# A change to a kernel

A Trainium2 kernel in Tile. Each change is traced through the code before it is run; then its result is given, and at the end why.

## The inputs

From the reference program:

~~~python
D_MODEL = 2048
BATCH = 1
SEQ = 256
DEPTH = 1
CHUNK = 64
EPS = 1e-6
A_HEAD_DIM = 64
A_WIDTH = D_MODEL // 2
A_HEADS = A_WIDTH // A_HEAD_DIM
A_LEFT_CHUNKS = 8
A_BAND = (A_LEFT_CHUNKS + 1) * CHUNK
MAX_REL = 128
N_REL = 2 * MAX_REL + 1
B_WIDTH = D_MODEL - A_WIDTH
B_GROUPS = 8
B_GROUP_DIM = B_WIDTH // B_GROUPS
B_BLOCK = 128
IN_WIDTH = 3 * A_WIDTH + 2 * B_WIDTH
D_FF = 5504
N_MOD = 9
kernel_name = "hybrid_chunk_attn_gmlp_macaron_block"
_first_inputs = setup_inputs
_narrow_inputs = setup_inputs
~~~

The reference program's inputs, by name, type and shape:

~~~text
x: float32 [1, 256, 2048]
c: float32 [1, 2048]
w_ada: float32 [1, 2048, 18432]
b_ada: float32 [1, 18432]
ffn1_pre_g: float32 [1, 2048]
ffn1_post_g: float32 [1, 2048]
ffn1_w_gu: float32 [1, 2048, 11008]
ffn1_w_down: float32 [1, 5504, 2048]
mix_pre_g: float32 [1, 2048]
mix_post_g: float32 [1, 2048]
w_in: float32 [1, 2048, 5120]
rel_bias: float32 [1, 16, 257]
ln_v_g: float32 [1, 1024]
ln_v_b: float32 [1, 1024]
w_s: float32 [1, 8, 128, 128]
b_s: float32 [1, 8, 128]
g_out_a: float32 [1, 1024]
g_out_b: float32 [1, 1024]
w_out: float32 [1, 2048, 2048]
ffn2_pre_g: float32 [1, 2048]
ffn2_post_g: float32 [1, 2048]
ffn2_w_gu: float32 [1, 2048, 11008]
ffn2_w_down: float32 [1, 5504, 2048]
~~~

## The kernel

This version passes the check below. Parts that the changes do not touch are left out, as marked.

~~~python
import math
from contextlib import ExitStack
import numpy as np
import concourse.bass as bass
import concourse.tile as tile
from concourse import mybir
from concourse.masks import make_identity
from concourse._compat import with_exitstack
F32 = mybir.dt.float32
F32R = mybir.dt.float32r
AF = mybir.ActivationFunctionType
ALU = mybir.AluOpType
AX = mybir.AxisListType
P = 128
D = 2048
KT = D // P
S = 256
NT = S // P
FF = 5504
AW = 1024
# ... lines 21 to 23 left out
CH = 512
CHUNKS = [(c, min(CH, FF - c)) for c in range(0, FF, CH)]
# ... lines 26 to 30 left out
V_GA, V_GB, V_BS = 96, 104, 112
V_N = 120
SH, SC, GT = (0, 3, 6), (1, 4, 7), (2, 5, 8)
@with_exitstack
def block_kernel(ctx: ExitStack, tc: tile.TileContext, a: dict, out: bass.AP):
    nc = tc.nc
    PSUM = bass.MemoryType.PSUM
    const = ctx.enter_context(tc.tile_pool(name="const", bufs=1))
    yp = ctx.enter_context(tc.tile_pool(name="yp", bufs=1))
    hp = ctx.enter_context(tc.tile_pool(name="hp", bufs=1))
    wraw = ctx.enter_context(tc.tile_pool(name="wraw", bufs=3))
    wsp = ctx.enter_context(tc.tile_pool(name="wsp", bufs=4))
    adap = ctx.enter_context(tc.tile_pool(name="adap", bufs=2))
    sm = ctx.enter_context(tc.tile_pool(name="sm", bufs=4))
    pmm = ctx.enter_context(tc.tile_pool(name="pmm", bufs=6, space=PSUM))
    ptr = ctx.enter_context(tc.tile_pool(name="ptr", bufs=2, space=PSUM))
    uid = [0]
    def nm(s):
        uid[0] += 1
        return f"{s}_{uid[0]}"
    dr = ctx.enter_context(tc.tile_pool(name="dr", bufs=1, space=bass.MemoryType.DRAM))
    x_dram = dr.tile([S, D], F32, tag="x1", name="x1")
    xs = ExitStack()
    xp = xs.enter_context(tc.tile_pool(name="xp1", bufs=1))
    def load_x(xp, src):
        res = [xp.tile([P, D], F32, tag=f"x{t}", name=nm(f"x{t}")) for t in range(NT)]
        for t in range(NT):
# ... lines 58 to 78 stand in the diff
        nc.tensor.matmul(ps, ah, wl, start=False, stop=False)
        nc.tensor.matmul(ps, al, wh, start=False, stop=stop)
    def load(src, off, n):
# ... lines 82 to 91 stand in the diff
    def rstd(ssq, n, width):
        tot = ssq
        if n > 1:
            tot = sm.tile([P, 1], F32, tag="tot", name=nm("tot"))
            nc.vector.tensor_reduce(tot, ssq, axis=AX.X, op=ALU.add)
        ms = sm.tile([P, 1], F32, tag="ms", name=nm("ms"))
        nc.vector.tensor_scalar(ms, tot, 1.0 / width, EPS, op0=ALU.mult, op1=ALU.add)
        r = sm.tile([P, 1], F32, tag="r", name=nm("r"), bufs=8)
        nc.gpsimd.tensor_tensor(r, ms, mhalf, op=ALU.pow)
        return r
    ada_queue = []
    def ada_block(m, kt):
        st = adap.tile([P, D], F32, tag="ada", name=nm("ada"))
        i = m * KT + kt
        nc.sync.dma_start(st, a["w_ada"][i * P:(i + 1) * P, :])
        nc.vector.tensor_tensor_reduce(
            out=st, in0=st, in1=c_bc, scale=1.0, scalar=bada[:, i:i + 1],
            op0=ALU.mult, op1=ALU.add, accum_out=mod[:, i:i + 1],
        )
    def gain(i, k0, k1):
        nc.vector.scalar_tensor_tensor(
            out=gmul[:, i * KT + k0:i * KT + k1], in0=mod[:, SC[i] * KT + k0:SC[i] * KT + k1],
            scalar=1.0, in1=vec[:, V_PRE[i] + k0:V_PRE[i] + k1], op0=ALU.add, op1=ALU.mult,
        )
    tick_acc = [0.0, 0.0]
    def tick():
        tick_acc[0] += tick_acc[1]
        while tick_acc[0] >= 1.0:
            tick_acc[0] -= 1.0
            if ada_queue:
                ada_block(*ada_queue.pop(0))
    def flush_ada():
        while ada_queue:
            ada_block(*ada_queue.pop(0))
    def gate(i, factor, gp):
        col = sm.tile([P, KT], F32, tag="gcol", name=nm("gcol"), bufs=1)
        nc.vector.scalar_tensor_tensor(
# ... lines 129 to 142 stand in the diff
                hp.tile([P, KT, S], F32R, tag="hlo", name=nm("hlo")))
    def split_act(h32, hi, lo):
        nc.scalar.copy(hi, h32)
        nc.vector.tensor_tensor(lo, h32, hi.bitcast(F32), op=ALU.subtract)
    def pre(i, x, t, ssq, h):
        hi, lo = h
        r = rstd(ssq, 4, D)
# ... lines 150 to 156 stand in the diff
            h32 = sm.tile([P, 4, P], F32, tag="h32", name=nm("h32"), bufs=2)
            for q in range(4):
                kt = 4 * j + q
                g1 = gmul[:, i * KT + kt:i * KT + kt + 1]
                s1 = mod[:, SH[i] * KT + kt:SH[i] * KT + kt + 1]
                if q % 2:
                    nc.scalar.activation(h32[:, q, :], ps[:, q, :], AF.Identity, bias=s1, scale=g1)
# ... lines 164 to 216 stand in the diff
                ah = ap_.tile([P, 4, P], F32R, tag=f"ah{t}", name=nm("ah"), bufs=2)
# ... lines 218 to 231 stand in the diff
                    k1 = min(nk, k0 + 2)
                    wh, wl = split(raw[:, k0 * CH:k1 * CH])
# ... lines 234 to 313 stand in the diff
        gain(0, kt, kt + 1)
        h32 = sm.tile([P, S], F32, tag="h32", name=nm("h32"), bufs=2)
# ... lines 316 to 340 stand in the diff
        ps = [[pmm.tile([P, CH], F32, tag="mm", name=nm("pj")) for _ in range(NT)] for _ in range(2)]
        for kt in range(0, KT, 2):
            raw = load(a["w_in"], win_off[0], 2048)
            win_off[0] += P * 2048
            tick()
            for q in range(2):
                wh, wl = split(raw[:, 1024 * q:1024 * (q + 1)])
                for b in range(2):
                    mv = (wh[:, b * CH:(b + 1) * CH], wl[:, b * CH:(b + 1) * CH])
                    for t in range(NT):
                        ts = slice(t * P, (t + 1) * P)
                        mm3(ps[b][t], (h[0][:, kt + q, ts], h[1][:, kt + q, ts]), mv, kt + q == 0, kt + q == KT - 1)
        return ps
    uv = [yp.tile([P, 2, AW], F32, tag=f"y{t}", name=nm("uv")) for t in range(NT)]
    with tc.tile_pool(name="bp", bufs=1) as bp:
        wst = bp.tile([P, GROUPS, P], F32, tag="wst", name="wst")
        nc.sync.dma_start(wst, a["w_s"])
        nc.gpsimd.memset(wst[64:128, :, 0:64], 0.0)
        lng = bp.tile([P, AW], F32, tag="lng", name="lng")
        nc.sync.dma_start(lng, a["ln_v_g"].partition_broadcast(P))
        lnb = bp.tile([P, AW], F32, tag="lnb", name="lnb")
        nc.sync.dma_start(lnb, a["ln_v_b"].partition_broadcast(P))
        ps = in_pair()
        for t in range(NT):
            v = uv[t][:, 1, :]
            for b in range(2):
                nc.scalar.activation(v[:, b * CH:(b + 1) * CH], ps[b][t], AF.Gelu)
            st = sm.tile([P, 2, 6], F32, tag="bst", name=nm("bst"), bufs=2)
            for b in range(2):
                nc.vector.bn_stats(st[:, b, :], v[:, b * CH:(b + 1) * CH])
            mv = sm.tile([P, 2], F32, tag="bmv", name=nm("bmv"), bufs=2)
            nc.vector.bn_aggr(mv, st)
            ve = sm.tile([P, 1], F32, tag="ms", name=nm("ve"))
            nc.vector.tensor_scalar(ve, mv[:, 1:2], EPS, None, op0=ALU.add)
            r = sm.tile([P, 1], F32, tag="r", name=nm("r"), bufs=8)
            nc.gpsimd.tensor_tensor(r, ve, mhalf, op=ALU.pow)
            nc.vector.tensor_scalar(v, v, mv[:, 0:1], r, op0=ALU.subtract, op1=ALU.mult)
            nc.vector.tensor_tensor(v, v, lng, op=ALU.mult)
            nc.vector.tensor_tensor(v, v, lnb, op=ALU.add)
        ps = in_pair()
        bsq = []
        for t in range(NT):
            u, v = uv[t][:, 0, :], uv[t][:, 1, :]
            for b in range(2):
                nc.scalar.activation(u[:, b * CH:(b + 1) * CH], ps[b][t], AF.Gelu)
            for j in range(2):
                zp = ptr.tile([P, 4, P], F32, tag="tr", name=nm("zp"))
                for q in range(4):
                    gi = 4 * j + q
                    nc.tensor.matmul(zp[:, q, :], wst[:, gi, :], v[:, gi * P:(gi + 1) * P], start=True, stop=True)
                for q in range(4):
                    gi = 4 * j + q
                    us = u[:, gi * P:(gi + 1) * P]
                    nc.vector.scalar_tensor_tensor(out=us, in0=zp[:, q, :], scalar=bt[:, gi:gi + 1], in1=us, op0=ALU.add, op1=ALU.mult)
# ... lines 395 to 400 stand in the diff
            nc.gpsimd.memset(kz[i][64:128, :, 0, :].bitcast(F32), 0.0)
            nc.gpsimd.memset(kz[i][0:64, :, 1, :].bitcast(F32), 0.0)
        oa = [at.tile([P, AW], F32, tag=f"oa{t}", name=f"oa{t}") for t in range(NT)]
        def load_bias(h0):
            bias = at.tile([P, 2, S], F32, tag="bias", name=nm("bias"), bufs=2)
            nc.sync.dma_start(bias, a["rel"][:, h0:h0 + 2, :])
            nc.gpsimd.memset(bias[0:64, :, S - 64:S], MASKED)
            return bias
        def qk_rows(ps, which, t, qt):
            row = at.tile([P, CH], F32, tag="row", name=nm("row"), bufs=2)
            ts = slice(t * P, (t + 1) * P)
            if which == 0:
                nc.scalar.mul(row, ps, 1.0 / math.sqrt(HD))
            else:
                nc.scalar.copy(row, ps)
            tp = ptr.tile([P, 4, P], F32, tag="tr", name=nm("qkt"))
            for q in range(4):
                nc.tensor.transpose(tp[:, q, :], row[:, q * P:(q + 1) * P], ident)
            if which == 0:
                nc.scalar.copy(qt[0][:, :, ts], tp)
                nc.vector.tensor_tensor(qt[1][:, :, ts], tp, qt[0][:, :, ts].bitcast(F32), op=ALU.subtract)
            else:
                for j in range(2):
                    ps_ = slice(64 * j, 64 * j + 64)
                    nc.scalar.copy(kz[0][ps_, :, j, ts], tp[ps_])
                    nc.vector.tensor_tensor(kz[1][ps_, :, j, ts], tp[ps_], kz[0][ps_, :, j, ts].bitcast(F32), op=ALU.subtract)
        def attend(gi, qt, vrow):
            for pr in range(4):
                bias = load_bias(gi * 8 + 2 * pr)
                for t in range(NT):
                    nk = P * (t + 1)
                    ts = slice(t * P, (t + 1) * P)
                    sp = pmm.tile([P, 2, S], F32, tag="mm", name=nm("sp"))
                    mm3(sp[:, :, :nk], (qt[0][:, pr, ts], qt[1][:, pr, ts]),
                        (kz[0][:, pr, :, :nk], kz[1][:, pr, :, :nk]), True, True)
                    sb = at.tile([P, 2, S], F32, tag="sb", name=nm("sb"), bufs=3)
                    mx = sm.tile([P, 2], F32, tag="mx", name=nm("mx"))
                    sumx = sm.tile([P, 2], F32, tag="sumx", name=nm("sumx"))
                    for j in range(2):
                        nc.vector.tensor_tensor_reduce(
                            out=sb[:, j, :nk], in0=sp[:, j, :nk], in1=bias[:, j, S - nk:S],
                            scale=-1.0, scalar=HUGE, op0=ALU.add, op1=ALU.min, accum_out=mx[:, j:j + 1],
                        )
                        nc.scalar.activation(sb[:, j, :nk], sb[:, j, :nk], AF.Exp, bias=mx[:, j:j + 1], scale=-1.0,
                                             accum_out=sumx[:, j:j + 1])
                    rs = sm.tile([P, 2], F32, tag="rs", name=nm("rs"))
                    nc.vector.reciprocal(rs, sumx)
                    pt = ptr.tile([P, 4, P], F32, tag="tr", name=nm("pt"))
                    nb = t + 1
                    for j in range(2):
                        for b in range(nb):
                            nc.tensor.transpose(pt[:, j * nb + b, :], sb[:, j, b * P:(b + 1) * P], ident)
                    pts = at.tile([P, 4, P], F32, tag="pts", name=nm("pts"), bufs=2)
                    nc.scalar.copy(pts[:, :2 * nb, :], pt[:, :2 * nb, :])
                    po = ptr.tile([P, 2, HD], F32, tag="tr", name=nm("po"))
                    for j in range(2):
                        hc = (2 * pr + j) * HD
                        for b in range(nb):
                            nc.tensor.matmul(po[:, j, :], pts[:, j * nb + b, :], vrow[b][:, hc:hc + HD],
                                             start=b == 0, stop=b == nb - 1)
                    for j in range(2):
                        hc = gi * CH + (2 * pr + j) * HD
                        nc.vector.tensor_scalar(oa[t][:, hc:hc + HD], po[:, j, :], rs[:, j:j + 1], None, op0=ALU.mult)
        def new_qt():
            return [at.tile([P, 4, S], F32R, tag=f"qt{i}", name=nm("qt")) for i in range(2)]
        def v_rows(ps):
            res = []
            for t in range(NT):
                vr = at.tile([P, CH], F32, tag=f"vr{t}", name=nm("vr"), bufs=2)
                nc.scalar.copy(vr, ps[t])
                res.append(vr)
            return res
# ... lines 473 to 475 left out
            qk_rows(pa[0][t], 0, t, qt)
        for t in range(NT):
            qk_rows(pa[1][t], 1, t, None)
        pb = in_pair()
        vr = [v_rows(pb[i]) for i in range(2)]
        attend(0, qt, vr[0])
        pc = in_pair()
        qt = new_qt()
        for t in range(NT):
            qk_rows(pc[0][t], 0, t, qt)
        for t in range(NT):
            qk_rows(pc[1][t], 1, t, None)
        m = new_h()
        def merge(rows, k0, vcol):
            for t in range(NT):
                ts = slice(t * P, (t + 1) * P)
                for j in range(2):
                    tp = ptr.tile([P, 4, P], F32, tag="tr", name=nm("mt"))
                    for q in range(4):
                        nc.tensor.transpose(tp[:, q, :], rows[t][:, (4 * j + q) * P:(4 * j + q + 1) * P], ident)
                    h32 = sm.tile([P, 4, P], F32, tag="h32", name=nm("h32"), bufs=2)
                    nc.vector.tensor_tensor(h32, tp, vec[:, vcol + 4 * j:vcol + 4 * j + 4].unsqueeze(2).to_broadcast([P, 4, P]), op=ALU.mult)
                    ks = slice(k0 + 4 * j, k0 + 4 * j + 4)
                    split_act(h32, m[0][:, ks, ts], m[1][:, ks, ts])
        merge([uv[t][:, 0, :] for t in range(NT)], 8, V_GB)
        rb = [rstd(bsq[t], 1, AW) for t in range(NT)]
# ... lines 502 to 529 stand in the diff
            for j in range(2):
                junk = sm.tile([P, CH], F32, tag="xn", name=nm("junk"), bufs=2)
                nc.scalar.activation(junk, oa[t][:, j * CH:(j + 1) * CH], AF.Square, accum_out=sq[:, j:j + 1])
# ... lines 533 to 579 stand in the diff
def _down(w):
# ... lines 581 to 587 stand in the diff
    return [np.stack([v[k + q, :, c, :] for q in range(2) for c in pr], axis=1)
            for pr in pairs for k in range(ks[0], ks[1], 2)]
def _cols(v):
    return np.asarray(v).reshape(-1, P).T
def kernel(**inputs):
    import concourse.bacc as _bacc
    import concourse.tile as _tile
    from concourse import mybir as _mybir
    from concourse.bass_utils import run_bass_kernel_spmd as _run
    w = {k: np.asarray(v) for k, v in inputs.items()}
    dist = np.clip(P + np.arange(P)[:, None] - np.arange(S)[None, :], -MAX_REL, MAX_REL) + MAX_REL
    arrays = {
        "x": w["x"][0],
        "c": w["c"][0],
        "w_ada": w["w_ada"][0].T,
        "b_ada": _cols(w["b_ada"][0]),
# ... lines 604 to 610 stand in the diff
        "ln_v_g": w["ln_v_g"][0],
# ... lines 612 to 618 stand in the diff
    feeds, args = {}, {}
    for name, v in arrays.items():
        v = np.ascontiguousarray(v)
        feeds[f"in_{name}_dram"] = v
        args[name] = nc.dram_tensor(f"in_{name}_dram", v.shape, _mybir.dt.from_np(v.dtype), kind="ExternalInput").ap()
    out = nc.dram_tensor("out_0_dram", (S, D), _mybir.dt.float32, kind="ExternalOutput").ap()
    with _tile.TileContext(nc) as tc:
        block_kernel(tc, args, out)
    r = _run(nc, [feeds], core_ids=[0])
    return r.results[0]["out_0_dram"].reshape(1, S, D)
~~~

## The check

Each version is built for the chip and then run in the instruction-level simulator with its race detector on. The run must end, and the outputs must be finite and agree with the reference within bounds. A version can fail by a data race, a semaphore race, a deadlock, NaN or inf, wrong values, a read of memory that it has not written, or a refusal by the build. The simulator fills memory that was never written with NaN and refuses most reads of bytes that still belong to an earlier tile. Tile gives a tile its slot at its first write; tiles of one tag take their slots in the order in which the code first writes them, while other ready work may be reordered; a deadlock over slots is found when the kernel is built. The race detector takes semaphore waits and drains, with what follows from them, as order. Queue order serves between TensorE's matmuls and transposes, except in the row-tile case below; on another engine it does not order a compute instruction's write after an earlier compute instruction's read, whatever the distance. It also counts as data races, when nothing orders them, two engines on one PSUM bank and 32-partition quadrant, reads included; two matmuls from different row tiles of one tiling mode into one bank and quadrant; and two Pool instructions in which different Q7 cores both read or both write the same 16 partitions, the cores being counted from each operand's start partition. A wait on an engine's compute instruction covers its earlier compute instructions. Most reads of SBUF or PSUM bytes last written under another tensor's name are refused, padding included.

## Change 1, to the kernel above

~~~diff
--- before.py
+++ after.py
@@ -58,21 +58,25 @@
             nc.sync.dma_start(res[t], src[t * P:(t + 1) * P, :])
         return res
     x = load_x(xp, a["x"])
+    c_row = yp.tile([P, D], F32, tag="y1", name="c_row")
+    nc.sync.dma_start(c_row[0:1, :], a["c"].unsqueeze(0))
     c_bc = const.tile([P, D], F32, tag="c_bc", name="c_bc")
-    nc.sync.dma_start(c_bc, a["c"].partition_broadcast(P))
     vec = const.tile([P, V_N], F32, tag="vec", name="vec")
     nc.sync.dma_start(vec, a["vec"])
     bada = const.tile([P, 9 * KT], F32, tag="bada", name="bada")
     nc.sync.dma_start(bada, a["b_ada"])
     ident = const.tile([P, P], F32, tag="ident", name="ident")
     make_identity(nc, ident)
-    ones = const.tile([P, P], F32, tag="ones", name="ones")
+    ones = sm.tile([KT, P], F32, tag="xn", name="ones", bufs=2)
     nc.gpsimd.memset(ones, 1.0)
     mhalf = const.tile([P, 1], F32, tag="mhalf", name="mhalf")
     nc.gpsimd.memset(mhalf, -0.5)
     mod = const.tile([P, 9 * KT], F32, tag="mod", name="mod")
     gmul = const.tile([P, 3 * KT], F32, tag="gmul", name="gmul")
-    nc.scalar.activation(c_bc, c_bc, AF.Silu)
+    for j in range(4):
+        ps = pmm.tile([P, CH], F32, tag="mm", name=nm("cps"))
+        nc.tensor.matmul(ps, ones[0:1, :], c_row[0:1, j * CH:(j + 1) * CH], start=True, stop=True)
+        nc.scalar.activation(c_bc[:, j * CH:(j + 1) * CH], ps, AF.Silu)
     def mm3(ps, st, mv, start, stop):
         (ah, al), (wh, wl) = st, mv
         nc.tensor.matmul(ps, ah, wh, start=start, stop=False)
@@ -82,10 +86,18 @@
         raw = wraw.tile([P, 2048], F32, tag="raw", name=nm("raw"))
         nc.sync.dma_start(raw[:, :n], src[off:off + P * n].rearrange("(p n) -> p n", p=P))
         return raw
+    slots = {"n": 0, "extra": None}
+    def slot(dt=F32R):
+        pool = wsp
+        if slots["extra"] is not None:
+            if slots["n"] % 7 >= 4:
+                pool = slots["extra"]
+            slots["n"] += 1
+        return (pool.tile([P, 1024], dt, tag="hi", name=nm("hi")),
+                pool.tile([P, 1024], dt, tag="lo", name=nm("lo")))
     def split(raw):
         n = raw.shape[1]
-        hi = wsp.tile([P, 1024], F32R, tag="hi", name=nm("hi"))
-        lo = wsp.tile([P, 1024], F32R, tag="lo", name=nm("lo"))
+        hi, lo = slot()
         nc.scalar.copy(hi[:, :n], raw)
         nc.vector.tensor_tensor(lo[:, :n], raw, hi[:, :n].bitcast(F32), op=ALU.subtract)
         return hi, lo
@@ -129,14 +141,14 @@
             out=col, in0=mod[:, GT[i] * KT:(GT[i] + 1) * KT], scalar=factor,
             in1=vec[:, V_POST[i]:V_POST[i] + KT], op0=ALU.mult, op1=ALU.mult,
         )
+        ps = ptr.tile([KT, P], F32, tag="tr", name=nm("gps"))
+        nc.tensor.transpose(ps, col, ident)
+        row = sm.tile([KT, P], F32, tag="xn", name=nm("grow"), bufs=2)
+        nc.scalar.copy(row, ps)
+        gd = dr.tile([KT, P], F32, tag=f"gd{i}", name=nm("gd"))
+        nc.sync.dma_start(gd, row)
         g = gp.tile([P, D], F32, tag="gate", name=nm("gate"))
-        for j in range(4):
-            dg = sm.tile([P, 4, P], F32, tag="dg", name=nm("dg"), bufs=1)
-            for q in range(4):
-                nc.vector.tensor_scalar(dg[:, q, :], ident, col[:, 4 * j + q:4 * j + q + 1], None, op0=ALU.mult)
-            ps = ptr.tile([P, CH], F32, tag="tr", name=nm("gps"))
-            nc.tensor.matmul(ps, ones, dg.rearrange("p q n -> p (q n)"), start=True, stop=True)
-            nc.scalar.copy(g[:, j * CH:(j + 1) * CH], ps)
+        nc.sync.dma_start(g, gd[:, :].rearrange("k p -> (k p)").partition_broadcast(P))
         return g
     def new_h():
         return (hp.tile([P, KT, S], F32R, tag="hhi", name=nm("hhi")),
@@ -150,7 +162,7 @@
         ts = slice(t * P, (t + 1) * P)
         for j in range(4):
             xn = sm.tile([P, CH], F32, tag="xn", name=nm("xn"), bufs=2)
-            nc.scalar.mul(xn, x[t][:, j * CH:(j + 1) * CH], r)
+            nc.vector.tensor_scalar(xn, x[t][:, j * CH:(j + 1) * CH], r, None, op0=ALU.mult)
             ps = ptr.tile([P, 4, P], F32, tag="tr", name=nm("xtp"))
             for q in range(4):
                 nc.tensor.transpose(ps[:, q, :], xn[:, q * P:(q + 1) * P], ident)
@@ -164,53 +176,79 @@
                 else:
                     nc.vector.tensor_scalar(h32[:, q, :], ps[:, q, :], g1, s1, op0=ALU.mult, op1=ALU.add)
             split_act(h32, hi[:, 4 * j:4 * j + 4, ts], lo[:, 4 * j:4 * j + 4, ts])
-    def post(x, t, y, ysq, g):
-        r = rstd(ysq, 4, D)
+    def y_done(t, n, y, ysq, g):
+        ns = slice(n * CH, (n + 1) * CH)
+        junk = sm.tile([P, CH], F32, tag="xn", name=nm("junk"), bufs=2)
+        nc.scalar.activation(junk, y[t][:, ns], AF.Square, accum_out=ysq[t][:, n:n + 1])
+        nc.vector.tensor_tensor(y[t][:, ns], y[t][:, ns], g[:, ns], op=ALU.mult)
+    def new_ysq():
+        return [sm.tile([P, 4], F32, tag="ysq", name=nm("ysq"), bufs=2) for _ in range(NT)]
+    def post(x, t, y, ysq):
+        r = rstd(ysq[t], 4, D)
         xsq = sm.tile([P, 4], F32, tag="xsq", name=nm("xsq"), bufs=2)
         for j in range(4):
             js = slice(j * CH, (j + 1) * CH)
-            nc.vector.scalar_tensor_tensor(out=y[:, js], in0=y[:, js], scalar=r, in1=g[:, js], op0=ALU.mult, op1=ALU.mult)
-            nc.vector.tensor_tensor(x[t][:, js], x[t][:, js], y[:, js], op=ALU.add)
-            nc.scalar.activation(y[:, js], x[t][:, js], AF.Square, accum_out=xsq[:, j:j + 1])
+            nc.vector.scalar_tensor_tensor(out=x[t][:, js], in0=y[t][:, js], scalar=r, in1=x[t][:, js], op0=ALU.mult, op1=ALU.add)
+            junk = sm.tile([P, CH], F32, tag="xn", name=nm("junk"), bufs=2)
+            nc.scalar.activation(junk, x[t][:, js], AF.Square, accum_out=xsq[:, j:j + 1])
         return xsq
-    def ffn(i, wgu, wdn, h, first, ap_):
+    def ffn(wgu, wdn, h, ap_, plan, rate, gate_of, finish):
         hi, lo = h
-        y = [yp.tile([P, D], F32, tag=f"y{t}", name=nm(f"y{t}")) for t in range(NT)] if not first else None
-        off = [0, 0]
-        state = {}
+        ps_of, acc, act_of, stat = {}, {}, {}, {}
         def hst(kt, t):
             return hi[:, kt, t * P:(t + 1) * P], lo[:, kt, t * P:(t + 1) * P]
-        def start(c):
-            w = CHUNKS[c][1]
-            state[c] = [[pmm.tile([P, CH], F32, tag="mm", name=nm("gu")) for _ in range(NT)] for _ in range(2)]
-        def steps(c, k0, k1):
-            w = CHUNKS[c][1]
-            for kt in range(k0, k1, 2):
-                raw = load(wgu, off[0], 4 * w)
-                off[0] += P * 4 * w
-                tick()
-                for q in range(2):
-                    wh, wl = split(raw[:, 2 * q * w:2 * (q + 1) * w])
-                    for b in range(2):
-                        mv = (wh[:, b * w:(b + 1) * w], wl[:, b * w:(b + 1) * w])
-                        for t in range(NT):
-                            mm3(state[c][b][t][:, :w], hst(kt + q, t), mv, kt + q == 0, kt + q == KT - 1)
+        def banks(n_tr=0):
+            res = [pmm.tile([P, CH], F32, tag="mm", name=nm("gu")) for _ in range(4 - n_tr)]
+            res += [ptr.tile([P, CH], F32, tag="tr", name=nm("gu")) for _ in range(n_tr)]
+            return [[res[2 * b + t] for t in range(NT)] for b in range(2)]
+        def visit(c, p, start, stop, bank_outer=False):
+            off, w = CHUNKS[c]
+            raw = load(wgu, 2 * D * off + p * P * 4 * w, 4 * w)
+            tick()
+            sp = [split(raw[:, 2 * q * w:2 * (q + 1) * w]) for q in range(2)]
+            todo = [(q, b, t) for q in range(2) for b in range(2) for t in range(NT)]
+            if bank_outer:
+                todo.sort(key=lambda v: (v[1], v[2], v[0]))
+            for q, b, t in todo:
+                mv = (sp[q][0][:, b * w:(b + 1) * w], sp[q][1][:, b * w:(b + 1) * w])
+                mm3(ps_of[c][b][t][:, :w], hst(2 * p + q, t), mv, start and q == 0, stop and q == 1)
+        def spill(c):
+            if c not in acc:
+                if c == [d for d, _ in plan if d != plan[0][0]][-1]:
+                    tl = yp.tile([P, D], F32, tag="y0", name=nm("acc"))
+                    acc[c] = [[tl[:, (2 * b + t) * CH:(2 * b + t + 1) * CH] for t in range(NT)] for b in range(2)]
+                else:
+                    pr = (slots["hold"].tile([P, 1024], F32, tag="hi", name=nm("acc")),
+                          slots["hold"].tile([P, 1024], F32, tag="lo", name=nm("acc")))
+                    acc[c] = [[pr[b][:, t * CH:(t + 1) * CH] for t in range(NT)] for b in range(2)]
+                for b in range(2):
+                    for t in range(NT):
+                        nc.scalar.copy(acc[c][b][t], ps_of[c][b][t])
+            else:
+                for b in range(2):
+                    for t in range(NT):
+                        nc.vector.tensor_tensor(acc[c][b][t], acc[c][b][t], ps_of[c][b][t], op=ALU.add)
+            del ps_of[c]
         def act(c):
             w = CHUNKS[c][1]
             res = []
             for t in range(NT):
-                g_ps, u_ps = state[c][0][t], state[c][1][t]
-                av = ap_.tile([P, CH], F32, tag="av", name=nm("av"), bufs=4)
-                nc.scalar.activation(av[:, :w], g_ps[:, :w], AF.Silu)
-                nc.vector.tensor_tensor(av[:, :w], av[:, :w], u_ps[:, :w], op=ALU.mult)
+                gu = [ps_of[c][b][t][:, :w] for b in range(2)]
+                if c in acc:
+                    for b in range(2):
+                        nc.vector.tensor_tensor(acc[c][b][t], acc[c][b][t], gu[b], op=ALU.add)
+                    gu = [acc[c][b][t] for b in range(2)]
+                av = ap_.tile([P, CH], F32, tag="av", name=nm("av"), bufs=2)
+                nc.scalar.activation(av[:, :w], gu[0], AF.Silu)
+                nc.vector.tensor_tensor(av[:, :w], av[:, :w], gu[1], op=ALU.mult)
                 res.append(av)
-            state[c] = res
+            act_of[c] = res
+            del ps_of[c]
         def trans(c):
-            w = CHUNKS[c][1]
-            nk = w // P
-            res = []
+            nk = CHUNKS[c][1] // P
+            stat[c] = []
             for t in range(NT):
-                av = state[c][t]
+                av = act_of[c][t]
                 ps = ptr.tile([P, 4, P], F32, tag="tr", name=nm("atp"))
                 for q in range(nk):
                     nc.tensor.transpose(ps[:, q, :], av[:, q * P:(q + 1) * P], ident)
@@ -218,14 +256,16 @@
                 al = ap_.tile([P, 4, P], F32R, tag=f"al{t}", name=nm("al"), bufs=2)
                 nc.scalar.copy(ah[:, :nk, :], ps[:, :nk, :])
                 nc.vector.tensor_tensor(al[:, :nk, :], ps[:, :nk, :], ah[:, :nk, :].bitcast(F32), op=ALU.subtract)
-                res.append((ah, al))
-            state[c] = res
-        def down(c, y, last=False):
-            nk = CHUNKS[c][1] // P
-            ysq = [sm.tile([P, 4], F32, tag="ysq", name=nm("ysq"), bufs=2) for _ in range(NT)] if last else None
+                stat[c].append((ah, al))
+        y = []
+        def down(c):
+            off, w = CHUNKS[c]
+            nk = w // P
+            fresh = not y
+            if fresh:
+                y.extend(yp.tile([P, D], F32, tag=f"y{t}", name=nm(f"y{t}")) for t in range(NT))
             for n in range(4):
-                raw = load(wdn, off[1], nk * CH)
-                off[1] += P * nk * CH
+                raw = load(wdn, D * off + n * P * nk * CH, nk * CH)
                 tick()
                 ps = [pmm.tile([P, CH], F32, tag="mm", name=nm("dn")) for _ in range(NT)]
                 for k0 in range(0, nk, 2):
@@ -234,80 +274,124 @@
                     for t in range(NT):
                         for k in range(k0, k1):
                             s = slice((k - k0) * CH, (k - k0 + 1) * CH)
-                            st = (state[c][t][0][:, k, :], state[c][t][1][:, k, :])
+                            st = (stat[c][t][0][:, k, :], stat[c][t][1][:, k, :])
                             mm3(ps[t], st, (wh[:, s], wl[:, s]), k == 0, k == nk - 1)
                 ns = slice(n * CH, (n + 1) * CH)
                 for t in range(NT):
-                    if c == 0:
+                    if fresh:
                         nc.scalar.copy(y[t][:, ns], ps[t])
                     else:
                         nc.vector.tensor_tensor(y[t][:, ns], y[t][:, ns], ps[t], op=ALU.add)
-                    if last:
-                        junk = sm.tile([P, CH], F32, tag="xn", name=nm("junk"), bufs=2)
-                        nc.scalar.activation(junk, y[t][:, ns], AF.Square, accum_out=ysq[t][:, n:n + 1])
-            return ysq
+        def down_last(c, g):
+            off, w = CHUNKS[c]
+            nk = w // P
+            ysq = new_ysq()
+            blocks = []
+            for i in range(nk):
+                raw = load(wdn, D * off + i * P * 2048, 2048)
+                tick()
+                for q in range(2):
+                    wh, wl = split(raw[:, q * 1024:(q + 1) * 1024])
+                    blocks += [(wh[:, :CH], wl[:, :CH]), (wh[:, CH:], wl[:, CH:])]
+            def mm(t, n):
+                ps = pmm.tile([P, CH], F32, tag="mm", name=nm("dn"))
+                for k in range(nk):
+                    mm3(ps, (stat[c][t][0][:, k, :], stat[c][t][1][:, k, :]), blocks[n * nk + k], k == 0, k == nk - 1)
+                return ps
+            def evac(t, n, ps):
+                ns = slice(n * CH, (n + 1) * CH)
+                nc.vector.tensor_tensor(y[t][:, ns], y[t][:, ns], ps, op=ALU.add)
+                y_done(t, n, y, ysq, g)
+            for n in range(4):
+                evac(0, n, mm(0, n))
+            late = [mm(1, n) for n in range(4)]
+            finish(0, y, ysq)
+            for n in range(4):
+                evac(1, n, late[n])
+            finish(1, y, ysq)
         C = len(CHUNKS)
-        if first:
-            for k in range(KT):
-                first(k)
-                if k == 0:
-                    banks = [pmm.tile([P, CH], F32, tag="mm", name=nm("gu0")) for _ in range(6)]
-                    banks += [ptr.tile([P, CH], F32, tag="tr", name=nm("gu0")) for _ in range(2)]
-                    for c in range(2):
-                        state[c] = [[banks[4 * c + 2 * b + t] for t in range(NT)] for b in range(2)]
-                raw = load(wgu, off[0], 4 * CH)
-                off[0] += P * 4 * CH
-                for c in range(2):
-                    wh, wl = split(raw[:, c * 1024:(c + 1) * 1024])
-                    for b in range(2):
-                        mv = (wh[:, b * CH:(b + 1) * CH], wl[:, b * CH:(b + 1) * CH])
-                        for t in range(NT):
-                            mm3(state[c][b][t], hst(k, t), mv, k == 0, k == KT - 1)
-            y = [yp.tile([P, D], F32, tag=f"y{t}", name=nm(f"y{t}")) for t in range(NT)]
-            act(1)
-            act(0)
-            start(2)
-            steps(2, 0, 4)
-            trans(0)
-            steps(2, 4, 8)
-            trans(1)
-            down(0, y)
-            steps(2, 8, KT)
-            act(2)
-            down(1, y)
-            nxt = 3
+        todo, ready = [], []
+        if plan:
+            kts, credit = 0, 0.0
+            held = plan[0][0]
+            for v, (c, p) in enumerate(plan):
+                while kts < 2 * p + 2:
+                    first(kts)
+                    kts += 1
+                fresh = c not in ps_of
+                if fresh:
+                    for o in [o for o in ps_of if o != held]:
+                        spill(o)
+                    ps_of[c] = banks(0 if c == held else 2)
+                rest = plan[v + 1:]
+                nxt = [d for d, _ in rest if d != held]
+                stop = c not in [d for d, _ in rest] or (c != held and nxt and nxt[0] != c)
+                visit(c, p, fresh, bool(stop), bank_outer=True)
+                credit += 0.4
+                while credit >= 1.0:
+                    credit -= 1.0
+                    if kts < KT:
+                        first(kts)
+                        kts += 1
+                if p == KT // 2 - 1:
+                    if ready:
+                        trans(ready[-1])
+                    act(c)
+                    ready.append(c)
+            for o in list(ps_of):
+                spill(o)
+            todo = [c for c in sorted(acc, reverse=True) if c not in ready]
+            started = todo + ready
+            todo += [c for c in range(C) if c not in started]
         else:
-            start(0)
-            steps(0, 0, KT)
-            act(0)
-            nxt = 1
-        for c in range(nxt, C):
-            start(c)
-            steps(c, 0, KT // 2)
-            trans(c - 1)
-            steps(c, KT // 2, KT)
+            todo = list(range(C))
+        tick_acc[1] = rate
+        for c in todo:
+            if plan and c not in acc and slots["extra"] is None:
+                slots["extra"] = slots["hold"]
+            p0 = max(p for d, p in plan if d == c) + 1 if c in acc else 0
+            pm, pe = (p0 + KT // 2) // 2, KT // 2
+            ps_of[c] = banks()
+            for p in range(p0, pe):
+                if p == pm:
+                    for r in ready:
+                        if r not in stat:
+                            trans(r)
+                visit(c, p, p == p0, p == pe - 1)
             act(c)
-            if c < C - 1:
-                down(c - 1, y)
-        down(C - 2, y)
-        trans(C - 1)
-        return y, down(C - 1, y, last=True)
+            if c == todo[-1]:
+                g = gate_of()
+            for r in ready:
+                down(r)
+            ready = [c]
+        trans(ready[0])
+        down_last(ready[0], g)
     h = new_h()
-    gs = ExitStack()
-    gp = gs.enter_context(tc.tile_pool(name="gp0", bufs=1))
-    xnT = [yp.tile([P, 8, S], F32, tag=f"y{t}", name=nm("xnT")) for t in range(2)]
+    pts = []
     for t in range(NT):
-        xsq = sm.tile([P, 1], F32, tag="xsq0", name=nm("xsq0"), bufs=2)
-        junk = gp.tile([P, D], F32, tag="gate", name=nm("junk"))
-        nc.scalar.activation(junk, x[t], AF.Square, accum_out=xsq)
-        r = rstd(xsq, 1, D)
+        xsq = sm.tile([P, 4], F32, tag="xsq", name=nm("xsq0"), bufs=2)
+        for j in range(4):
+            junk = sm.tile([P, CH], F32, tag="h32", name=nm("junk"), bufs=2)
+            nc.scalar.activation(junk, x[t][:, j * CH:(j + 1) * CH], AF.Square, accum_out=xsq[:, j:j + 1])
+        r = rstd(xsq, 4, D)
         for j in range(4):
             xn = sm.tile([P, CH], F32, tag="xn", name=nm("xn"), bufs=2)
-            nc.scalar.mul(xn, x[t][:, j * CH:(j + 1) * CH], r)
-            ps = ptr.tile([P, 4, P], F32, tag="tr", name=nm("xtp"))
+            nc.vector.tensor_scalar(xn, x[t][:, j * CH:(j + 1) * CH], r, None, op0=ALU.mult)
+            if len(pts) < 6:
+                ps = pmm.tile([P, 4, P], F32, tag="mm", name=nm("xtp"))
+            else:
+                ps = ptr.tile([P, 4, P], F32, tag="tr", name=nm("xtp"))
             for q in range(4):
                 nc.tensor.transpose(ps[:, q, :], xn[:, q * P:(q + 1) * P], ident)
-            nc.scalar.copy(xnT[j // 2][:, 4 * (j % 2):4 * (j % 2) + 4, t * P:(t + 1) * P], ps)
+            pts.append(ps)
+    xnT = [xp.tile([P, 8, S], F32, tag=f"x{i}", name=nm("xnT")) for i in range(2)]
+    for j in range(4):
+        for t in range(NT):
+            dst = xnT[j // 2][:, 4 * (j % 2):4 * (j % 2) + 4, t * P:(t + 1) * P]
+            if t:
+                nc.scalar.copy(dst, pts[4 * t + j])
+            else:
+                nc.vector.tensor_copy(dst, pts[4 * t + j])
     def first(kt):
         ada_block(SC[0], kt)
         ada_block(SH[0], kt)
@@ -316,25 +400,29 @@
         nc.scalar.activation(h32, xnT[kt // 8][:, kt % 8, :], AF.Identity,
                              bias=mod[:, SH[0] * KT + kt:SH[0] * KT + kt + 1], scale=gmul[:, kt:kt + 1])
         split_act(h32, h[0][:, kt, :], h[1][:, kt, :])
-    gs.close()
-    ada_queue += [(GT[0], k) for k in range(KT)]
-    ada_queue += [(m, k) for m in (SC[1], SH[1], SC[2]) for k in range(KT)]
-    tick_acc[1] = 64 / (10 * 12)
-    with tc.tile_pool(name="ap1", bufs=2) as ap_:
-        y, ysq = ffn(0, a["w_gu1"], a["w_dn1"], h, first, ap_)
-    flush_ada()
-    gain(1, 0, KT)
-    gain(2, 0, KT)
-    h = new_h()
-    with tc.tile_pool(name="gp1", bufs=1) as gp:
-        g = gate(0, 0.5, gp)
-        for t in range(NT):
-            xsq = post(x, t, y[t], ysq[t], g)
-            pre(1, x, t, xsq, h)
-            nc.sync.dma_start(x_dram[t * P:(t + 1) * P, :], x[t])
-    xs.close()
-    ada_queue += [(m, k) for m in (GT[1], SH[2]) for k in range(KT)]
-    tick_acc[1] = 0.7
+    PLAN = ([(0, 0), (1, 0), (2, 0), (3, 0), (4, 0)]
+            + [(4, 1), (0, 1), (3, 1), (2, 1), (1, 1)]
+            + [(1, 2), (0, 2), (0, 3), (1, 3), (2, 2), (2, 3), (3, 2), (3, 3), (4, 2), (4, 3)]
+            + [(4, 4), (0, 4), (4, 5), (0, 5), (4, 6), (0, 6), (4, 7), (0, 7)])
+    wx = ExitStack()
+    slots["hold"] = wx.enter_context(tc.tile_pool(name="wx1", bufs=3))
+    h2, x1 = [], []
+    with tc.tile_pool(name="ap1", bufs=2) as ap_, tc.tile_pool(name="gp1", bufs=1) as gp:
+        def gate1():
+            flush_ada()
+            gain(1, 0, KT)
+            x1.extend(load_x(xp, a["x"]))
+            return gate(0, 0.5, gp)
+        def finish1(t, y, ysq):
+            if not h2:
+                h2.extend(new_h())
+            pre(1, x1, t, post(x1, t, y, ysq), h2)
+            nc.sync.dma_start(x_dram[t * P:(t + 1) * P, :], x1[t])
+        ada_queue += [(m, k) for m in (GT[0], SC[1], SH[1]) for k in range(KT)]
+        ffn(a["w_gu1"], a["w_dn1"], h, ap_, PLAN, 0.6, gate1, finish1)
+    h = h2
+    ada_queue += [(m, k) for m in (SC[2], SH[2], GT[1]) for k in range(KT)]
+    tick_acc[1] = 1.0
     bt = vec[:, V_BS:V_BS + GROUPS]
     win_off = [0]
     def in_pair():
@@ -395,6 +483,9 @@
             sq = sm.tile([P, 1], F32, tag="bsq", name=nm("bsq"), bufs=2)
             nc.scalar.activation(v, u, AF.Square, accum_out=sq)
             bsq.append(sq)
+    slots["extra"] = None
+    wx.close()
+    xs.close()
     with tc.tile_pool(name="at", bufs=1) as at:
         kz = [at.tile([P, 4, 2, S], F32R, tag=f"kz{i}", name=f"kz{i}") for i in range(2)]
         for i in range(2):
@@ -502,28 +593,33 @@
         attend(1, qt, vr[1])
         wo_off = [0]
         y = [uv[t].rearrange("p a b -> p (a b)") for t in range(NT)]
-        def out_pair(half, evac):
+        def wo_visit(kt, k0, n_mm):
+            raw = load(a["w_out"], wo_off[0], 2048)
+            wo_off[0] += P * 2048
+            tick()
+            return [split(raw[:, 1024 * q:1024 * (q + 1)]) for q in range(2)]
+        def wo_mm(ps, sp, k0, kt, t):
+            for b in range(2):
+                mv = (sp[0][:, b * CH:(b + 1) * CH], sp[1][:, b * CH:(b + 1) * CH])
+                ts = slice(t * P, (t + 1) * P)
+                mm3(ps[b][t], (m[0][:, k0 + kt, ts], m[1][:, k0 + kt, ts]), mv, kt == 0, kt == 7)
+        def wo_banks():
+            return [[pmm.tile([P, CH], F32, tag="mm", name=nm("wo")) for _ in range(NT)] for _ in range(2)]
+        def out_pair(half, n2):
             k0 = 8 if half == 0 else 0
-            for n2 in range(2):
-                ps = [[pmm.tile([P, CH], F32, tag="mm", name=nm("wo")) for _ in range(NT)] for _ in range(2)]
-                for kt in range(0, 8, 2):
-                    raw = load(a["w_out"], wo_off[0], 2048)
-                    wo_off[0] += P * 2048
-                    tick()
-                    for q in range(2):
-                        wh, wl = split(raw[:, 1024 * q:1024 * (q + 1)])
-                        for b in range(2):
-                            mv = (wh[:, b * CH:(b + 1) * CH], wl[:, b * CH:(b + 1) * CH])
-                            for t in range(NT):
-                                ts = slice(t * P, (t + 1) * P)
-                                kk = k0 + kt + q
-                                mm3(ps[b][t], (m[0][:, kk, ts], m[1][:, kk, ts]), mv, kt + q == 0, kt + q == 7)
-                for t in range(NT):
-                    for b in range(2):
-                        evac(t, 2 * n2 + b, ps[b][t])
-        def evac_b(t, n, ps):
-            nc.scalar.mul(y[t][:, n * CH:(n + 1) * CH], ps, rb[t])
-        out_pair(0, evac_b)
+            ps = wo_banks()
+            for kt in range(0, 8, 2):
+                sp = wo_visit(kt, k0, 2)
+                for q in range(2):
+                    for t in range(NT):
+                        wo_mm(ps, sp[q], k0, kt + q, t)
+            return ps
+        for n2 in range(2):
+            ps = out_pair(0, n2)
+            for t in range(NT):
+                for b in range(2):
+                    n = 2 * n2 + b
+                    nc.scalar.mul(y[t][:, n * CH:(n + 1) * CH], ps[b][t], rb[t])
         asq = []
         for t in range(NT):
             sq = sm.tile([P, 2], F32, tag="asq", name=nm("asq"), bufs=2)
@@ -533,47 +629,57 @@
             asq.append(sq)
         ra = [rstd(asq[t], 2, AW) for t in range(NT)]
         merge(oa, 0, V_GA)
-        ysq = [sm.tile([P, 4], F32, tag="ysq", name=nm("ysq"), bufs=2) for _ in range(NT)]
+    xp = ctx.enter_context(tc.tile_pool(name="xp2", bufs=1))
+    wx2 = ctx.enter_context(tc.tile_pool(name="wx2", bufs=3))
+    x2, h3 = [], []
+    with tc.tile_pool(name="gp2", bufs=1) as gp:
+        ysq = new_ysq()
         def evac_a(t, n, ps):
             ns = slice(n * CH, (n + 1) * CH)
             nc.vector.scalar_tensor_tensor(out=y[t][:, ns], in0=ps, scalar=ra[t], in1=y[t][:, ns], op0=ALU.mult, op1=ALU.add)
-            junk = sm.tile([P, CH], F32, tag="xn", name=nm("junk"), bufs=2)
-            nc.scalar.activation(junk, y[t][:, ns], AF.Square, accum_out=ysq[t][:, n:n + 1])
-        out_pair(1, evac_a)
-    flush_ada()
-    h = new_h()
-    xp = ctx.enter_context(tc.tile_pool(name="xp2", bufs=1))
-    x = load_x(xp, x_dram)
-    with tc.tile_pool(name="gp2", bufs=1) as gp:
+            y_done(t, n, y, ysq, g)
+        flush_ada()
+        gain(2, 0, KT)
         g = gate(1, 1.0, gp)
-        for t in range(NT):
-            xsq = post(x, t, y[t], ysq[t], g)
-            pre(2, x, t, xsq, h)
+        ps = out_pair(1, 0)
+        slots["extra"], slots["n"] = wx2, 0
+        x2.extend(load_x(xp, x_dram))
+        for t in range(NT):
+            for b in range(2):
+                evac_a(t, b, ps[b][t])
+        LAG = 6
+        ps = wo_banks()
+        sp = []
+        for kt in range(8 + LAG):
+            if kt < 8 and kt % 2 == 0:
+                sp += wo_visit(kt, 0, 2)
+            if kt < 8:
+                wo_mm(ps, sp[kt], 0, kt, 0)
+            if kt >= LAG:
+                wo_mm(ps, sp[kt - LAG], 0, kt - LAG, 1)
+        h3.extend(new_h())
+        for t in range(NT):
+            for b in range(2):
+                evac_a(t, 2 + b, ps[b][t])
+            pre(2, x2, t, post(x2, t, y, ysq), h3)
     ada_queue += [(GT[2], k) for k in range(KT)]
-    tick_acc[1] = 0.2
-    with tc.tile_pool(name="ap2", bufs=2) as ap_:
-        y, ysq = ffn(2, a["w_gu2"], a["w_dn2"], h, None, ap_)
-    flush_ada()
-    gp = ctx.enter_context(tc.tile_pool(name="gp3", bufs=1))
-    g = gate(2, 0.5, gp)
-    for t in range(NT):
-        r = rstd(ysq[t], 4, D)
-        for j in range(4):
-            js = slice(j * CH, (j + 1) * CH)
-            nc.vector.scalar_tensor_tensor(out=y[t][:, js], in0=y[t][:, js], scalar=r, in1=g[:, js], op0=ALU.mult, op1=ALU.mult)
-            nc.vector.tensor_tensor(x[t][:, js], x[t][:, js], y[t][:, js], op=ALU.add)
-            nc.sync.dma_start(out[t * P:(t + 1) * P, js], x[t][:, js])
+    with tc.tile_pool(name="ap2", bufs=2) as ap_, tc.tile_pool(name="gp3", bufs=1) as gp:
+        def gate3():
+            flush_ada()
+            return gate(2, 0.5, gp)
+        def finish3(t, y, ysq):
+            r = rstd(ysq[t], 4, D)
+            for j in range(4):
+                js = slice(j * CH, (j + 1) * CH)
+                nc.vector.scalar_tensor_tensor(out=x2[t][:, js], in0=y[t][:, js], scalar=r, in1=x2[t][:, js], op0=ALU.mult, op1=ALU.add)
+                nc.sync.dma_start(out[t * P:(t + 1) * P, js], x2[t][:, js])
+        ffn(a["w_gu2"], a["w_dn2"], h3, ap_, None, 0.15, gate3, finish3)
 def _flat(units):
     return np.concatenate([np.ascontiguousarray(u).reshape(-1) for u in units])
-def _gu(w, paired):
+def _gu(w):
     g, u = w[:, :FF].reshape(KT, P, FF), w[:, FF:].reshape(KT, P, FF)
     units = []
-    rest = CHUNKS
-    if paired:
-        for k in range(KT):
-            units.append(np.stack([g[k, :, 0:CH], u[k, :, 0:CH], g[k, :, CH:2 * CH], u[k, :, CH:2 * CH]], axis=1))
-        rest = CHUNKS[2:]
-    for c, n in rest:
+    for c, n in CHUNKS:
         for k in range(0, KT, 2):
             units.append(np.stack([v[k + q, :, c:c + n] for q in range(2) for v in (g, u)], axis=1))
     return _flat(units)
@@ -581,7 +687,10 @@
     units = []
     for c, n in CHUNKS:
         blk = w[c:c + n].reshape(n // P, P, 4, CH)
-        units += [blk[:, :, j, :].transpose(1, 0, 2) for j in range(4)]
+        if c != CHUNKS[-1][0]:
+            units += [blk[:, :, j, :].transpose(1, 0, 2) for j in range(4)]
+    seq = [blk[k, :, j, :] for j in range(4) for k in range(n // P)]
+    units += [np.stack(seq[i:i + 4], axis=1) for i in range(0, len(seq), 4)]
     return _flat(units)
 def _pairs(w, ks, pairs):
     v = w.reshape(-1, P, w.shape[1] // CH, CH)
@@ -604,7 +713,7 @@
         "vec": np.concatenate([_cols(w[k][0]) for k in (
             "ffn1_pre_g", "mix_pre_g", "ffn2_pre_g", "ffn1_post_g", "mix_post_g", "ffn2_post_g",
             "g_out_a", "g_out_b", "b_s")], axis=1),
-        "w_gu1": _gu(w["ffn1_w_gu"][0], True),
+        "w_gu1": _gu(w["ffn1_w_gu"][0]),
         "w_dn1": _down(w["ffn1_w_down"][0]),
         "w_in": _flat(_pairs(w["w_in"][0], (0, KT), ((8, 9), (6, 7), (0, 2), (4, 5), (1, 3)))),
         "rel": w["rel_bias"][0][:, dist].transpose(1, 0, 2),
@@ -612,7 +721,7 @@
         "ln_v_b": w["ln_v_b"][0],
         "w_s": w["w_s"][0].transpose(2, 0, 1),
         "w_out": _flat(_pairs(w["w_out"][0], (8, 16), ((0, 1), (2, 3))) + _pairs(w["w_out"][0], (0, 8), ((0, 1), (2, 3)))),
-        "w_gu2": _gu(w["ffn2_w_gu"][0], False),
+        "w_gu2": _gu(w["ffn2_w_gu"][0]),
         "w_dn2": _down(w["ffn2_w_down"][0]),
     }
     nc = _bacc.Bacc("TRN2", target_bir_lowering=False, num_devices=1)
~~~

### Trace

1. Hunks in order.
 - Setup: `c_row` (yp, tag y1), `ones` moves to sm tag xn, `c_bc` is built by four K=1 matmuls through pmm.
 - `slot()`: rotates hi/lo between wsp (4) and an extra pool (3).
 - `gate`: transpose, DRAM tile `gd{i}`, broadcast load; tag dg goes.
 - `pre`, `y_done`, `new_ysq`, `post`: row scaling moves to VectorE, and the gate is multiplied in before the norm.
 - `ffn`: visit plan, `spill`, `acc`, `down_last`.
 - Prologue: eight transposes held in PSUM, `xnT` in xp.
 - Mixer: pools wx1, wx2, a lagged second `w_out` pass.
 - Host: `_gu`, `_down` layouts.

2. Conditioning vector. Only `c_row[0:1, :]` is written and only `c_row[0:1, j * CH:...]` is read. `ones[0:1, :]` is [1,128], so K=1, M=128, N=512, one bank each. All four matmuls lie in the same row position and in separate tiles. Silu reads PSUM and writes each 512 columns of `c_bc`, so all 2048 are covered. This closes.

3. Space, FFN 1, bytes per partition.
 - const: 8192+480+576+512+32+576+192 = 10560.
 - yp 16384; hp 32768; wraw 24576; wsp 32768; adap 16384.
 - sm: xn 4096, h32 4096; small tags at 32-byte padding: tot 128, ms 128, r 256, gcol 64, xsq 64, ysq 64, mx/sumx/rs 384, bst 128, bmv/bsq/asq 192 = 1408. Total 9600.
 - Subtotal 143040. xp1 16384, wx1 24576, ap1 (av 4096, ah/al 16384) 20480, gp1 8192. Sum 212672.
 The Trainium skill's SBUF page gives about 208 KiB usable after the DMA scratch, which is 212992. It fits, by a few hundred bytes at most. FFN 2 with xp2, wx2, ap2, gp3 has the same sum. The at phase (59392) gives 202432. The margin is thin, and the limit is stated as approximate.

4. Prologue. `pts` takes six pmm and two ptr banks, which is all eight; the `cps` tiles are free after Silu. `xnT` reuses tags x0, x1; its first copy comes after all xn reads of both x tiles, and none of those reads needs `xnT`. `4 * t + j` matches the append order. No cycle.

5. Plan by hand; `held` = 0.
 - (0,0): four pmm. (1,0): two pmm, two ptr. (2,0): spill 1 to hold pair 1. (3,0): spill 2. (4,0): spill 3; all three hold slots are used. (4,1) continues. (3,1): spill 4; the last non-held chunk in the plan is 4, so it goes to yp y0.
 - (2,1) spills 3 by add, (1,1) spills 2, (2,2) spills 1, and so on.
 - (4,7): `act(4)`; (0,7): `trans(4)`, `act(0)`.
 Could a spill read an open group? For (1,0) the next non-held chunk is 2, so stop is true; for (4,0) the next is 4, so it stays open and is not spilled. (4,1) stops before (3,1). Each restart has `fresh` true, so `start` goes to q=0 of every bank. This closes.

6. Does every p get counted once? Chunks 1, 2, 3 have p 0–3 in the plan and resume at `p0` = 4; chunks 0 and 4 have all eight. `todo` = [3,2,1,5,…,10]. `while kts < 2 * p + 2` writes h before each visit reads it. Queue blocks are not ticked early, since `tick_acc[1]` is 0 until `rate`.

7. Slot lives. av has two buffers: `trans(ready[-1])` precedes `act(0)`, and `trans` at `pm` precedes each later `act`. ah/al have two: stat 4 and 0 are both live until `down(4)`, `down(0)` after `act(3)`; `trans(3)` comes later. y0: `acc[4]` is last read in `act(4)`, before y is first written by `down(4)`. y1: `c_row` is long finished. At c=5 `slots["extra"]` becomes the hold pool, after `act(1)` read the last acc. Each acc tile is fully written by its first spill: two 512 halves, or four quarters on y0.

8. `down_last`, chunk 10: w=384, nk=3, six splits held against seven slots; six consecutive counts take at most 4 wsp and 3 extra. blocks has 12 entries, index `n * nk + k` up to 11. Host `seq` runs j outer, k inner, 12 blocks in three 2048-wide units, so they agree. Offsets: `D * off` equals the rows before it times 2048. `late` holds four banks while `evac(0, n)` frees the others; six suffice. `pre` uses ptr only.

9. `_gu`: a chunk holds 16·128·2·w = 4096w values, and the offset `2 * D * off + p * P * 4 * w` matches. Column order (q, g/u) matches `sp[q]` and `b * w`.

10. Gate: `row[k,p]` = `col[p,k]`, and flattening "k p" gives d = 128k+p. The store and load go through one Tile-tracked DRAM tile, so the load waits for the store's semaphore; the DMA page of the Trainium skill says queue order alone would not do. gcol reads GT[i] after `flush_ada()` in all three callers. `tr` output is 16 partitions, and only those are read.

11. Lagged pass: is there a slot deadlock? `slots["n"]` = 0; splits 0–3 are wsp, 4–6 wx2, 7 wsp again. At kt=6 `wo_visit` asks for splits 6 and 7 while split 0 still awaits `wo_mm(ps, sp[0], 0, 0, 1)`, which stands later in the code. Eight splits against seven slots looks bad. Split 7's copy waits for that matmul; the matmul needs only sp[0] and two banks, and TensorE before it runs `sp[6]`, which has a slot. The copies of split 6 precede split 7 on both ScalarE and VectorE. The banks come from `evac_a` of the previous ps, issued earlier. The first matmul needing split 7 comes after the release. No cycle.

12. Mixer order. `h3` first writes follow all m reads in code and need nothing from later. r has eight buffers: between ra[0] and its last use fewer than eight are written. `gain(2...)` and `gate(1...)` follow the flush of SC[2], SH[2], GT[1]. wx closes before xs, the reverse of opening, and `slots["extra"] = None` precedes the at-phase splits. x_dram is written by `finish1` before `load_x(xp, x_dram)`.

13. Arithmetic. `y_done` squares y before the product with g, so the norm is of the raw y; `post` then forms y·g·r + x. The in-place product after Square is a write after a read on another engine, tracked through the tile. In `pre`, `tensor_scalar` with a [P,1] operand r gives the same value as the former scale.

14. Weighing. No fault follows from the printed lines. The riskiest places are split 7 in the lagged pass, closed by `sp[6]` and `sp[0]` needing nothing of split 7, and the thin space margin. A pass is forecast, the space sum being the main doubt.

Verdict before the run: it passes the check (chance of passing: 77 in 100).

### Result

The version passed the check.

## Why change 1 passed

A near version deadlocked:

~~~text
DeadlockException: Deadlock detected!
Tile acc_116_549 (needed by I-551, InstTensorCopy from kernel.py::226) is waiting for a slot of tag 'hi' of pool 'wx1' (bufs=3); all of that tag's slots are held by acc_67_327, acc_81_382, acc_92_426.
Tile acc_117_550 (needed by I-553, InstTensorCopy from kernel.py::226) is waiting for a slot of tag 'lo' of pool 'wx1' (bufs=3); all of that tag's slots are held by acc_68_328, acc_82_383, acc_93_427.
Tile gu_118_555 (needed by I-569, InstMatmult from kernel.py::82) is waiting for a slot of tag 'mm' of pool 'pmm' (bufs=6); all of that tag's slots are held by gu_49_251, gu_50_252, gu_51_253, gu_52_254, gu_94_432, gu_95_433.
[cut]
~~~

From that version to this one:

~~~diff
--- before.py
+++ after.py
@@ -215,5 +215,5 @@
         def spill(c):
             if c not in acc:
-                if c == plan[-1][0]:
+                if c == [d for d, _ in plan if d != plan[0][0]][-1]:
                     tl = yp.tile([P, D], F32, tag="y0", name=nm("acc"))
                     acc[c] = [[tl[:, (2 * b + t) * CH:(2 * b + t + 1) * CH] for t in range(NT)] for b in range(2)]
~~~

The tightest place is `spill`: `wx1` has three `hi`/`lo` pairs, but `PLAN` parks four chunks. Opening chunks 2, 3 and 4 spills 1, 2 and 3; the visit (3,1) spills 4. Accumulators 1 to 3 are last read in their own `act`, in the `todo` loop after the plan, so no pair frees earlier.

`if c == [d for d, _ in plan if d != plan[0][0]][-1]:` yields 4, since `plan[0][0]` is the held chunk 0. Chunk 4 therefore goes to the `y0` tile, whose other users do not overlap it: `act(4)` ends its use before `down(4)` first writes y.

In the near version `plan[-1][0]` was 0. The held chunk is never spilled, so the branch never fired and chunk 4 asked for a fourth pair. The message shows this: `acc_116_549` and `acc_117_550` wait while three `acc` tiles hold each tag. Likely chunk 4 still holds `gu_94_432` and `gu_95_433` and chunk 0 the other four `mm` banks, so `gu_118_555`, the reopened chunk 3, waits behind the spill.

The deciding rule is Tile's: a slot is taken at first write and kept until its last access, read or write. The code and message give the counts. The build stopped, so nothing reached a chip.

The trace in hindsight. The forecast was right. Step 5 decided it, by running the plan: three hold pairs used at (4,0), then "the last non-held chunk in the plan is 4, so it goes to yp y0". Step 7 added that `acc[4]` is finished before y takes that tag. Step 14 ranked split 7 of the lagged pass and the thin space margin as riskiest, while the near version broke in `spill`; that place was already closed in step 5. The pass settles both doubts for the build: the total of 212672 bytes fits, and split 7 finds its slot. The upper limit, taken from a skill page's approximate figure, was the one unsure input.

To carry over. When partial sums are parked in a pool with fixed slots, run the visit plan by hand, count the tiles live before the first release, and evaluate the condition that diverts the extra one with the plan's real entries.
